# A change to a kernel

A Trainium2 kernel in raw Bass for eight cores. Each change is traced through the code before it is run; then its result is given, and at the end why.

## The inputs

From the reference program:

~~~python
D_MODEL = 2048
BATCH = 8
SEQ = 2048
DEPTH = 1
SSM_WIDTH = D_MODEL // 2
SSM_GROUP = 16
SSM_GROUPS = SSM_WIDTH // SSM_GROUP
SSM_STATE = 64
DT_MIN = 1e-3
DT_MAX = 1e-1
CONV_WIDTH = D_MODEL // 2
CONV_K = 3
D_FF = 5504
EPS = 1e-6
IN_COLS = SSM_WIDTH + 3 * CONV_WIDTH + 2 * D_MODEL
kernel_name = "hybrid_s5_shortconv_macaron_block"
def setup_inputs(seed: int = 0) -> dict:
    key = jax.random.key(seed)
    ks = jax.random.split(key, 32)
    f32 = jnp.float32
    D, F, W, CW, G, N, C = D_MODEL, D_FF, SSM_WIDTH, CONV_WIDTH, SSM_GROUPS, SSM_STATE, SSM_GROUP
    def nrm(k, shape, scale):
        return jax.random.normal(k, shape, f32) * scale
    def gain(k, n):
        return 1.0 + 0.02 * jax.random.normal(k, (n,), f32)
    return {
        "x": jax.random.normal(ks[0], (BATCH, SEQ, D), f32),
        "ffn1_norm": gain(ks[1], D),
        "ffn1_w_gate": nrm(ks[2], (D, F), D ** -0.5),
        "ffn1_w_up": nrm(ks[3], (D, F), D ** -0.5),
        "ffn1_w_down": nrm(ks[4], (F, D), F ** -0.5),
        "mix_norm": gain(ks[5], D),
        "w_in": nrm(ks[6], (D, IN_COLS), D ** -0.5),
        "ssm_lambda_re": -0.5 + 0.01 * jax.random.normal(ks[7], (G, N), f32),
        "ssm_lambda_im": math.pi * jnp.broadcast_to(jnp.arange(N, dtype=f32), (G, N))
                         + 0.01 * jax.random.normal(ks[8], (G, N), f32),
        "ssm_log_dt": jax.random.uniform(ks[9], (G,), f32, math.log(DT_MIN), math.log(DT_MAX)),
        "ssm_b_re": nrm(ks[10], (G, N, C), (2 * C) ** -0.5),
        "ssm_b_im": nrm(ks[11], (G, N, C), (2 * C) ** -0.5),
        "ssm_c_re": nrm(ks[12], (G, C, N), N ** -0.5),
        "ssm_c_im": nrm(ks[13], (G, C, N), N ** -0.5),
        "ssm_d": nrm(ks[14], (W,), 1.0),
        "ssm_w_glu": nrm(ks[15], (W, W), W ** -0.5),
        "ssm_b_glu": nrm(ks[16], (W,), 0.01),
        "ssm_w_out": nrm(ks[17], (W, D), W ** -0.5),
        "conv_w": nrm(ks[18], (CONV_K, CW), CONV_K ** -0.5),
        "conv_b": nrm(ks[19], (CW,), 0.01),
        "conv_w_out": nrm(ks[20], (CW, D), CW ** -0.5),
        "w_o": nrm(ks[21], (D, D), D ** -0.5),
        "ffn2_norm": gain(ks[22], D),
        "ffn2_w_gate": nrm(ks[23], (D, F), D ** -0.5),
        "ffn2_w_up": nrm(ks[24], (D, F), D ** -0.5),
        "ffn2_w_down": nrm(ks[25], (F, D), F ** -0.5),
        "final_norm": gain(ks[26], D),
    }
~~~

## The kernel

This version passes the check below. Parts that the changes do not touch are left out, as marked.

~~~python
import numpy as np
import concourse.bass as bass
import concourse.mybir as mybir
from concourse.bass_utils import run_bass_kernel_spmd
F32 = mybir.dt.float32
BF16 = mybir.dt.bfloat16
AF = mybir.ActivationFunctionType
ALU = mybir.AluOpType
D = 2048
S = 2048
ND = D // 128
FF = 5504
NF = FF // 128
CH = 1024
NCH = S // CH
L = 8
NM = CH // L
W = 1024
G = 64
TWO_PI = float(2 * np.pi)
MAGIC = 12582912.0
C_G1, C_GM, C_G2, C_CW, C_CB, C_SD, C_BG, C_SC2PI, C_GF = 0, 16, 32, 48, 72, 80, 88, 96, 97
WT = 2048
NB = 16
SWB = 4 * 192 + 4 * 128 + 4 * 256
SWI = 4 * 192
TBM = NM + 1
NSLOT = 6
I_R, I_INIT, I_LAST, I_COSL, I_SINL, I_T6, I_T7 = range(7)
LEAD = 3
NNB = 5
FGROUPS = ((0, 14), (14, 14), (28, 15))
HALF = 7
HROWS = ((0, 0), (1, 0), (0, 1), (1, 1))
DROWS = ((0, 0), (0, 1), (1, 0), (1, 1))
class Unit:
    def __init__(self, uid, kind, c, n, nk, loads, rows, info):
        self.uid, self.kind, self.c, self.n, self.nk, self.loads, self.rows, self.info = uid, kind, c, n, nk, loads, rows, info
        self.bank = {}
        self.seven = False
def work_order():
    steps, loads, side, units = [], [], [], []
# ... lines 43 to 45 left out
    def weight(*src):
        loads.append(src)
        return len(loads) - 1
    def tick(n=1):
        for _ in range(n):
            for g in list(side):
                try:
                    next(g)
                except StopIteration:
                    side.remove(g)
    def drain():
        while side:
            tick()
    def unit(kind, c, n, nk, srcs, rows, **info):
        u = Unit(len(units), kind, c, n, nk, [weight(*s) for s in srcs], rows, info)
        units.append(u)
        return u
    def part(u, k):
        u.bank[k] = rot["n"] % rot["banks"]
        rot["n"] += 1
        steps.append(("mm", u, k))
        steps.append(("ep", u, k))
    def whole(u, after=None):
        for k in range(4):
            part(u, k)
            tick()
    def finish(u):
        steps.append(("w", u, "P4"))
        steps.append(("c", u, "c12"))
        if u.kind == "gu":
            steps.append(("c", u, "m1"))
        else:
            steps.append(("c", u, "r21"))
        steps.append(("c", u, "c21"))
        if u.kind == "gu":
            steps.append(("c", u, "m0"))
            pair(u)
        late["unit"] = None
    def pair(u):
        if u.info.get("pair") is not None:
            steps.append(("at", u.info["s"], u.info["g"], u.info["pair"]))
    def stored(u, i):
        if u.kind == "dn":
            steps.append(("h_store", u, i))
            home[u.c, 2 * u.n + i] = (u.info["slot"], i, u.uid)
    def seven(u, nxt, first_done=False, early=None, ahead=None):
        u.seven = True
        u.info["set"] = late["n"] % 2
        late["n"] += 1
        p = late["unit"]
        if not first_done:
            steps.append(("w", u, "P1"))
            steps.append(("c", u, "t1"))
        if early is not None:
            early.info["set"] = late["n"] % 2
            steps.append(("w", early, "P1"))
            steps.append(("c", early, "t1"))
        if ahead is not None:
            ahead(0)
        if p is not None and p.kind == "dn":
            for q in ("r22", "c22", "x", "r12", "c12", "r21"):
                steps.append(("c", p, q))
            stored(p, 0)
        elif p is not None:
            steps.append(("c", p, "c12"))
            steps.append(("s", u, 3))
            steps.append(("c", p, "m1"))
            steps.append(("s", u, 4))
        tick()
        steps.append(("w", u, "P6"))
        steps.append(("c", u, "t2"))
        if p is not None:
            steps.append(("w", p, "P4"))
            steps.append(("c", p, "c21"))
            if p.kind == "gu":
                steps.append(("c", p, "m0"))
                pair(p)
        if ahead is not None:
            ahead(1)
        if p is not None:
            stored(p, 1)
        tick()
        if nxt is not None:
            steps.append(("s", nxt, 1))
        steps.append(("w", u, "P5"))
        steps.append(("c", u, "t5"))
        if nxt is not None:
            steps.append(("s", nxt, 2))
        tick()
        steps.append(("w", u, "P2"))
        if u.kind == "dn":
            if nxt is not None:
                steps.append(("s", nxt, 3))
                steps.append(("s", nxt, 4))
        else:
            steps.append(("c", u, "x"))
            if nxt is not None and nxt.info.get("first") and nxt.kind == "dn":
                steps.append(("s", nxt, 3))
                steps.append(("s", nxt, 4))
        steps.append(("w", u, "P7"))
        if u.kind != "dn":
            steps.append(("c", u, "c22"))
        tick()
        steps.append(("w", u, "P3"))
        late["unit"] = u
    def begin_seven(u):
        late["sums"].extend([("s", u, k) for k in (1, 2, 3, 4)])
        late["sums"] = None
    def norm_load(tag, c, d):
        steps.append(("a_load", tag, c, d, home.get((c, d))))
    def rows_load(tag, c, d):
        k = rot["nb"]
        rot["nb"] += 1
        steps.append(("n_load", tag, c, d, k, home.get((c, d))))
        return k
    def apply(tag, c, gcol):
        for d in range(NNB):
            norm_load(tag, c, d)
        yield
        yield
        for d in range(ND):
            steps.append(("n_apply", tag, d, gcol))
            if d + NNB < ND:
                norm_load(tag, c, d + NNB)
            if d >= 8 and tag in (1, 4, 5):
                steps.append(("ut", tag, d - 8))
            yield
            if d % 2:
                yield
    def first_sums(prepare):
        for _ in range(22):
            yield
        for _ in prepare:
            pass
        for j in range(8):
            steps.append(("ut", 0, j))
            yield
    def x_stat(c):
        ks = [rows_load("x%d" % c, c, d) for d in range(2)]
# ... lines 185 to 195 left out
    def final_rows():
        for d in range(ND):
            k = rows_load("f", 0, d)
            yield
            yield
            yield
            yield
            steps.append(("f_out", d, k))
            yield
            yield
# ... lines 206 to 233 left out
    def then(*gens):
        for g in gens:
            for _ in g:
                yield
    def rows_units(s, us, last, scale, src_x, nxt):
        for u in us:
            u.info.update(scale=scale, last=last, tag=s + 2, slot=(u.n if u.kind == "wo" else rot["h"]) % 3, final=last and s == 5)
            rot["h"] += 1
        ahead = nxt if nxt is not None else iter(())
        def load(u, i):
            steps.append(("h_load", u, i, None if src_x else home[u.c, 2 * u.n + i]))
        for u in us[:2]:
            load(u, 0)
            load(u, 1)
        for k, u in enumerate(us):
            for p in range(4):
                part(u, p)
                next(ahead, None)
                if p % 2:
                    i = p // 2
                    if not u.info["final"]:
                        steps.append(("h_store", u, i))
                        home[u.c, 2 * u.n + i] = (u.info["slot"], i, u.uid)
                    if last:
                        steps.append(("h_sq", u, i))
                    if k + 2 < len(us):
                        load(us[k + 2], i)
                tick()
                if k == len(us) - 1 and p == 1:
                    late["sums"] = []
                    steps.append(late["sums"])
        for _ in ahead:
            pass
    def rows_seven(s, us, src_x, nxt):
        for u in us:
            u.info.update(scale=0.5, last=False, tag=s + 2, slot=rot["h"] % 3, final=False)
            rot["h"] += 1
        def load(u, i):
            steps.append(("h_load", u, i, None if src_x else home[u.c, 2 * u.n + i]))
        load(us[0], 0)
        load(us[0], 1)
        for k, u in enumerate(us):
            n1 = us[k + 1] if k + 1 < len(us) else None
            seven(u, n1 or nxt, first_done=(k == 1), early=us[1] if k == 0 else None, ahead=None if n1 is None else (lambda i, n1=n1: load(n1, i)))
# ... lines 278 to 316 left out
    def mixer(s, c, nxt):
        todo = {}
        def at(u, *st):
            todo.setdefault(u, []).append(st)
# ... lines 321 to 347 left out
        if c + 1 < NCH:
            steps.append(("carry",))
        gates = []
        rot["banks"] = 6
        def gate(i):
            gates.append(unit("ga", c, i, 8, (("gate", 2 * i), ("gate", 2 * i + 1)), HROWS, s=s, end=(i == 15)))
        gate(0)
        for k in range(4):
            part(gates[0], k)
        for mp in range(4):
            w = weight("glu", mp)
            for q in range(2):
                for h in range(2):
                    steps.append(("glu", c, 2 * mp + q, h, w, q, 6 + rot["z"] % 2))
                    rot["z"] += 1
        woc = weight("oc", 0)
        for i in range(1, 17):
            if i < 16:
                gate(i)
                nwoc = weight("oc", i)
                for k in range(4):
                    part(gates[i], k)
            for h in range(2):
                for q in range(2):
                    steps.append(("zz", c, i - 1, h, q, woc, 6 + rot["z"] % 2))
                    rot["z"] += 1
                steps.append(("merge", c, i - 1, h))
            woc = nwoc
        ds = [unit("wo", c, p, 8, (("wo", 2 * p), ("wo", 2 * p + 1)), DROWS, first=(p == 0), s=s) for p in range(8)]
        rows_units(s, ds, True, 1.0, False, apply(*nxt))
    steps.append(("begin",))
    for d in range(ND):
        steps.append(("b_load", 0, d))
    for d in range(ND):
# ... lines 382 to 400 left out
    for st in steps:
        flat.extend(st if isinstance(st, list) else [st])
    return flat, loads, units
class Known:
    def __init__(self, before):
        self.before = before
        self.now = {}
        self.n = {}
    def add(self, name, step, key):
        self.n[name] = self.n.get(name, 0) + step
        assert (name, key) not in self.now, (name, key)
        self.now[name, key] = self.n[name]
        return step
    def val(self, name, key):
        return 1 if self.before is None else self.before[name, key]
def build():
    return build_pass(build_pass(None)[1])[0]
def build_pass(before):
    nc = bass.Bass("TRN2", target_bir_lowering=False)
    known = Known(before)
    ORDER, LOADS, UNITS = work_order()
    sem = {}
    def sm(name):
        if name not in sem:
            sem[name] = nc.alloc_semaphore(name=name)
        return sem[name]
    def one(name, *key):
        return known.add(name, 1, key)
    def dma(name, *key):
        return known.add(name, 16, key)
    def at(name, *key):
        return known.val(name, key)
    for name in ("pe", "act", "dve"):
        sm(name)
    def din(name, shape, dt=F32):
        return nc.dram_tensor(name, list(shape), dt, kind="ExternalInput").ap()
    def dscr(name, shape, dt):
        return nc.dram_tensor(name, list(shape), dt, kind="Internal").ap()
# ... lines 439 to 455 left out
    out = nc.dram_tensor("out", [NCH, D, CH], F32, kind="ExternalOutput").ap()
# ... lines 457 to 463 left out
    SBB = (nc.sbuf_base + 63) // 64 * 64
    SBE = nc.sbuf_usable_end
    nc.sbuf_tensor("fence", [128, SBE - SBB - 64], mybir.dt.uint8).__enter__()
    def size(shape, dt):
        n = 2 if dt == BF16 else 4
        for s_ in shape[1:]:
            n *= s_
        return (n + 31) // 32 * 32
    def buf(name, shape, dt, off):
        assert off % 32 == 0 and SBB + off + size(shape, dt) <= SBE, (name, off)
        return nc.alloc_sbuf_tensor_at(name, list(shape), dt, offset=SBB + off)
    class Heap:
        def __init__(self, off, end):
            self.off, self.end = off, end
        def __call__(self, name, shape, dt=F32):
            t = buf(name, shape, dt, self.off)
            self.off += size(shape, dt)
            assert self.off <= self.end, (name, self.off, self.end)
            return t
    pb = [nc.psum_tensor("pb%d" % i, [128, 512], F32).__enter__() for i in range(8)]
    O_U = 0
    O_UX = O_U + 32768
    O_RING = O_UX + 24576
    O_S = O_RING + NSLOT * 4096
    O_T = O_S + 12288
    O_C = O_T + 16384
# ... lines 490 to 498 left out
    O_R = const.off
    O_END = SBE - SBB
    uT = buf("uT", [128, ND, CH], BF16, O_U)
    ring = [buf("ring%d" % i, [128, WT], BF16, O_RING + 4096 * i) for i in range(NSLOT)]
    tmp = [buf("tmp%d" % k, [128, 512], F32, O_T + 2048 * k) for k in range(8)]
# ... lines 504 to 507 left out
    O_HB = O_R + 53248
# ... lines 509 to 519 left out
    TB = [mh("TB%d" % k, [128, 2, 4, TBM]) for k in range(2)]
    a1 = mh("a1_", [128, 4, NM])
    a2 = mh("a2_", [128, 4, NM])
    Z = [mh("Z%d" % k, [128, 4, TBM]) for k in range(2)]
    W1 = [mh("W1_%d" % k, [128, 4, NM], BF16) for k in range(2)]
    W2 = [mh("W2_%d" % k, [128, 4, NM], BF16) for k in range(2)]
    ysb = [mh("ysb%d" % k, [128, 4, NM]) for k in range(2)]
    yre = mh("yre", [128, CH])
    v32 = mh("v32", [128, CH])
    mv = Heap(mh.off, O_END)
    vst = [mv("vst%d" % k, [128, CH]) for k in range(2)]
    zt = buf("zt", [128, 10, NM], F32, mh.off)
    ms = Heap(O_S, O_T)
    vbf = [ms("vbf%d" % k, [128, CH], BF16) for k in range(2)]
    cacc = [ms("cacc%d" % k, [128, CH]) for k in range(2)]
    ya2 = buf("ya2", [128, 8, CH], BF16, O_R + 32768)
    mg = buf("mg", [128, 16, CH], BF16, O_R + 49152)
    hbM = [[buf("hbm%d%d" % (q, i), [128, CH], F32, O_R + 4096 * (2 * q + i)) for i in range(2)] for q in range(3)]
    sqM = buf("sqm", [128, CH], F32, O_R + 32768)
# ... lines 539 to 541 left out
    dt_, ld_, th, ph, t0, t1, t2, fre, fim = [hh(n + "_s", [128, G]) for n in ("dt", "ld", "th", "ph", "t0", "t1", "t2", "fre", "fim")]
# ... lines 543 to 545 left out
    CK = hh("CK", [128, G, 16])
# ... lines 547 to 570 left out
    def smv(i):
        return sml[:, i, :]
    def col(k):
        return vec[:, k:k + 1]
    def gsl(b):
        return slice(4 * b, 4 * b + 4)
    def hcols(h):
        return slice(512 * h, 512 * h + 512)
    def hrow(u, i):
        if u.info["final"] and 2 * u.n + i < 14:
            return hfin[2 * u.n + i]
        return hin(u, i)
    def hin(u, i):
        return (hbM if u.kind == "wo" else hbF)[u.info["slot"]][i]
    def hsem(u, i):
        return "%d%d" % (u.info["slot"], i)
    NBOF = {}
    for st in ORDER:
        if st[0] == "n_load":
            NBOF[st[4]] = nbF[st[4] % 2]
    UBY = {}
    for u in UNITS:
        UBY[u.kind, u.c, u.info["s"], u.info.get("g", 0), u.n] = u
    GU_END = {u.info["s"]: u for u in UNITS if u.kind in ("gu", "ga") and u.info["end"]}
    BEFORE, in_slot = {}, {}
    for u in UNITS:
        if u.kind in ("dn", "wo"):
            BEFORE[u.uid] = in_slot.get(u.info["slot"])
            in_slot[u.info["slot"]] = u
    CONV_END = {c: UBY["bb", c, 2 + c, 0, 3] for c in range(NCH)}
    ZRING = {}
    for st in ORDER:
# ... lines 603 to 606 left out
    FREED = dict(ZRING)
# ... lines 608 to 610 left out
    FIRST7 = {}
    for st in ORDER:
        if st[0] == "w":
            FIRST7.setdefault((st[1].kind, st[1].info["s"], st[1].info.get("g", 0), st[2]), st[1].uid)
    def gu_done(u):
        return ("w", u.uid, "P4") if u.seven else ("mm", u.uid, 3)
    def is_first(u, p):
        return FIRST7[u.kind, u.info["s"], u.info.get("g", 0), p] == u.uid
    def bank(u, p):
        return 3 * u.info["set"] + {"P1": 0, "P2": 0, "P6": 1, "P7": 1, "P4": 1, "P5": 2, "P3": 2}[p]
    def pe_program(e):
        bank_free = {}
        def wait_bank(k):
            if k in bank_free:
                e.wait_ge(sem[bank_free[k][0]], at(*bank_free[k]))
        def wait_weight(w):
            e.wait_ge(sm("ring%d" % (w % NSLOT)), 16 * (w // NSLOT + 1))
        def stat_mm(tag, h, b):
            wait_bank(b)
            e.matmul(pb[b][:], ones[:], acc[:, hcols(h)], start=True, stop=True).then_inc(sem["pe"], one("pe", "stat", tag, h))
            bank_free[b] = ("act", "root", tag, h)
        e.wait_ge(sem["dve"], at("dve", "cst"))
        for st in ORDER:
            k0 = st[0]
            if k0 == "mm":
# ... lines 636 to 650 left out
                elif u.kind == "dn":
                    nk = u.info["nf"]
                    if u.info["first"] and k == 0:
                        f0 = FGROUPS[u.info["g"]][0]
                        for ul in UNITS:
                            if ul.kind == "gu" and ul.info["s"] == u.info["s"] and ul.info["end"] and f0 <= ul.n < f0 + nk:
                                e.wait_ge(sem["dve"], at("dve", "mul", ul.uid, 0 if ul.seven else 1))
                    rhs = act
                else:
                    if u.info["first"] and k == 0:
                        e.wait_ge(sem["dve"], at("dve", "merge", u.c, 15, 1))
                    rhs = mg
                for kc in range(nk):
                    ins = e.matmul(pb[b][:], ring[wn % NSLOT][:, kc * 128:(kc + 1) * 128], rhs[:, kc, hcols(h)], start=(kc == 0), stop=(kc == nk - 1))
                ins.then_inc(sem["pe"], one("pe", "mm", u.uid, k))
                on_act = {"gu": i == 0, "v": True, "cv": i == 0, "bb": False, "ga": True, "dn": False, "wo": False}[u.kind]
                bank_free[b] = ("act" if on_act else "dve", "ep", u.uid, k)
            elif k0 == "w":
# ... lines 669 to 675 left out
                left = {"P1": row[0], "P2": row[0][:, half], "P3": sums[2], "P4": row[1][:, half], "P5": sums[0], "P6": sums[1], "P7": row[1]}[p]
                wait_bank(bk)
                if p == "P1":
                    wait_weight(u.loads[0])
                elif p == "P4":
                    wait_weight(u.loads[1])
                elif p in ("P3", "P5", "P6", "P7"):
                    e.wait_ge(sem["dve"], at("dve", "s", u.uid, {"P3": 4, "P5": 1, "P6": 2, "P7": 3}[p]))
                if u.kind == "dn" and is_first(u, p):
                    if p == "P1":
# ... lines 686 to 688 left out
                        e.wait_ge(sem["dve"], at("dve", "at", s, u.info["g"], HALF - 1))
                elif u.kind == "gu" and is_first(u, p) and (u.info["g"] == 0 or (s == 0 and u.info["g"] == 1)):
                    if p == "P1" and s:
                        e.wait_ge(sem["dve"], at("dve", "n_apply", s, ND - 1))
                    elif p == "P6":
                        e.wait_ge(sem["dve"], at("dve", "ut", s, 7))
                for kc in range(kh):
                    rhs = {"P1": full[:, kc, lo], "P2": full[:, kh + kc, lo], "P3": full[:, kh + kc, hi], "P4": t4_[:, kc, :], "P5": t1_[:, kc, :], "P6": t2_[:, kc, :], "P7": full[:, kc, hi]}[p]
                    ins = e.matmul(pb[bk][:], left[:, kc * 128:(kc + 1) * 128], rhs, start=(kc == 0 and p not in ("P2", "P4")), stop=(kc == kh - 1), skip_group_check=(p in ("P2", "P4")))
                ins.then_inc(sem["pe"], one("pe", "w", u.uid, p))
                reader = {"P1": "t1", "P2": "x", "P6": "t2", "P7": "c22", "P4": "c21", "P5": "t5", "P3": "c12"}[p]
                bank_free[bk] = ("act" if p == "P1" or (p == "P2" and u.kind == "gu") else "dve", "c", u.uid, reader)
            elif k0 == "b_stat":
                h = st[1]
                e.wait_ge(sem["dve"], at("dve", "b_acc", h))
                stat_mm(0, h, 6 + h)
            elif k0 in ("stat", "t_stat"):
                tag = 7 if k0 == "t_stat" else st[1]
# ... lines 707 to 781 left out
    def act_program(e):
        def root(tag, h, b):
            e.wait_ge(sem["pe"], at("pe", "stat", tag, h))
            e.activation(out=rstd[:, hcols(h)], in_=pb[b][:], func=AF.Sqrt, scale=1.0 / D, bias=cst[:, 0:1]).then_inc(sem["act"], one("act", "root", tag, h))
        def square(tag, d, src, sq):
            if d == 0:
                if tag:
                    e.wait_ge(sem["pe"], at("pe", "stat", tag - 1, 1))
                e.activation(out=acc[:], in_=src[:], func=AF.Square).then_inc(sem["act"], one("act", "sq", tag, d))
            else:
                if d > 1:
                    e.wait_ge(sem["dve"], at("dve", "acc", tag, d - 1))
                e.activation(out=sq[:], in_=src[:], func=AF.Square).then_inc(sem["act"], one("act", "sq", tag, d))
        e.wait_ge(sm("vec"), at("vec"))
        e.wait_ge(sem["dve"], at("dve", "cst"))
        tcount = {}
        for st in ORDER:
            k0 = st[0]
            if k0 == "ep":
                _, u, k = st
                i, h = u.rows[k]
                if u.kind == "gu" and i == 0:
                    t = SGT[u.uid, h]
                    e.wait_ge(sem["pe"], at("pe", "mm", u.uid, k))
                    if t in tcount:
                        e.wait_ge(sem["dve"], at(*tcount[t]))
                    elif u.uid < 6:
                        e.wait_ge(sem["dve"], at("dve", "b_acc", 1))
                    e.activation(out=tmp[t][:], in_=pb[u.bank[k]][:], func=AF.Silu).then_inc(sem["act"], one("act", "ep", u.uid, k))
                    tcount[t] = ("dve", "mul", u.uid, h)
                elif u.kind == "v":
                    e.wait_ge(sem["pe"], at("pe", "mm", u.uid, k))
                    if h == 0 and u.n:
                        e.wait_ge(sm("vst%d" % i), at("vst%d" % i, u.c, 2 * u.n - 2 + i))
                        e.wait_ge(sem["dve"], at("dve", "vbf", u.c, 2 * u.n - 2 + i))
                    elif h == 0:
                        e.wait_ge(sem["dve"], at("dve", "acc", u.info["s"] + 1, ND - 1))
                        for q in range(3):
                            for r in range(2):
                                nm = "hs%d%d" % (q, r)
                                e.wait_ge(sm(nm), at(nm, *HS_END[u.info["s"] - 1][q, r]))
                    e.activation(out=vst[i][:, hcols(h)], in_=pb[u.bank[k]][:], func=AF.Copy).then_inc(sem["act"], one("act", "ep", u.uid, k))
                elif u.kind == "cv":
                    if i == 0:
                        t = SGT[u.uid, h]
                        e.wait_ge(sem["pe"], at("pe", "mm", u.uid, k))
                        if t in tcount:
                            e.wait_ge(sem["dve"], at(*tcount[t]))
                        e.activation(out=tmp[t][:], in_=pb[u.bank[k]][:], func=AF.Copy).then_inc(sem["act"], one("act", "ep", u.uid, k))
                        tcount[t] = ("dve", "ep", u.uid, k + 1)
                    elif h == 1:
                        cb, c = u.n, u.c
                        e.wait_ge(sem["dve"], at("dve", "ep", u.uid, 3))
                        if c == 0:
                            e.wait_ge(sem["dve"], at("dve", "ztpad", cb))
                        else:
                            e.activation(out=zt[:, 0:2, 0], in_=zcar[:, cb, :], func=AF.Copy).then_inc(sem["act"], one("act", "zc_in", c, cb))
                        e.activation(out=zt[:, 0:2, 1:NM], in_=zt[:, L:L + 2, 0:NM - 1], func=AF.Copy).then_inc(sem["act"], one("act", "z_pad", c, cb))
                        if c + 1 < NCH:
                            e.activation(out=zcar[:, cb, :], in_=zt[:, L:L + 2, NM - 1], func=AF.Copy).then_inc(sem["act"], one("act", "zc_out", c, cb))
                        if cb >= 2:
                            ub = UBY["bb", c, u.info["s"], 0, cb // 2 - 1]
                            e.wait_ge(sem["dve"], at("dve", "ep", ub.uid, 3))
                        zf = zt[:].rearrange("p a b -> p (a b)")
                        e.activation(out=cacc[cb % 2][:], in_=zf[:, 2 * NM:10 * NM], func=AF.Identity, scale=col(C_CW + 16 + cb), bias=col(C_CB + cb)).then_inc(sem["act"], one("act", "cacc", c, cb))
                elif u.kind == "ga":
                    t = 4 * (u.n % 2) + 2 * i + h
                    e.wait_ge(sem["pe"], at("pe", "mm", u.uid, k))
                    if u.n >= 2:
                        e.wait_ge(sem["dve"], at("dve", "merge", u.c, u.n - 2, h))
                    elif t in tcount:
                        e.wait_ge(sem["dve"], at(*tcount[t]))
                    e.activation(out=tmp[t][:], in_=pb[u.bank[k]][:], func=AF.Sigmoid).then_inc(sem["act"], one("act", "ep", u.uid, k))
                    tcount[t] = ("dve", "merge", u.c, u.n, h)
            elif k0 == "c":
                _, u, q = st
                z = u.info["set"]
                if q == "t1":
                    e.wait_ge(sem["pe"], at("pe", "w", u.uid, "P1"))
                    if z in tcount:
                        e.wait_ge(sem["dve"], at(*tcount[z]))
                    e.activation(out=tmp[z][:], in_=pb[bank(u, "P1")][:], func=AF.Copy).then_inc(sem["act"], one("act", "c", u.uid, "t1"))
                    tcount[z] = ("dve", "c", u.uid, "t2")
                    tcount[2 + z] = ("dve", "c", u.uid, "c21" if u.kind == "gu" else "r21")
                    tcount[4] = ("dve", "c", u.uid, "c12" if u.kind == "gu" else "r12")
                elif q == "x" and u.kind == "gu":
                    e.wait_ge(sem["pe"], at("pe", "w", u.uid, "P2"))
                    if 5 in tcount:
                        e.wait_ge(sem["dve"], at(*tcount[5]))
                    e.activation(out=tmp[5][:], in_=pb[bank(u, "P2")][:], func=AF.Silu).then_inc(sem["act"], one("act", "c", u.uid, "x"))
                    tcount[5] = ("dve", "c", u.uid, "m0")
                elif q == "c12" and u.kind == "gu":
                    e.wait_ge(sem["dve"], at("dve", "c", u.uid, "c12"))
                    e.activation(out=tmp[6][:], in_=tmp[6][:], func=AF.Silu).then_inc(sem["act"], one("act", "c", u.uid, "sg1"))
                    tcount[6] = ("dve", "c", u.uid, "m1")
                    tcount[7] = ("dve", "c", u.uid, "m0")
            elif k0 == "h_sq":
                _, u, i = st
                d = 2 * u.n + i
                e.wait_ge(sem["dve"], at("dve", "ep", u.uid, 2 * i + 1))
                square(u.info["tag"], d, hrow(u, i), sqM if u.kind == "wo" else sqF)
            elif k0 == "x_sq":
# ... lines 884 to 886 left out
            elif k0 == "b_sq":
# ... lines 888 to 891 left out
                else:
                    n = 15 * h + d - 1
                    if n >= 4:
                        e.wait_ge(sem["dve"], at("dve", "b_add", n - 4))
                    e.activation(out=tmp[n % 4][:], in_=xs[d][:, hcols(h)], func=AF.Square).then_inc(sem["act"], one("act", "b_sq", h, d))
            elif k0 == "b_stat":
                root(0, st[1], 6 + st[1])
# ... lines 899 to 981 left out
    def dve_program(e):
        def prev(*key):
            e.wait_ge(sem["dve"], at("dve", *key))
        def tt(out_, a, b, op, *key):
            return e.tensor_tensor(out=out_, in0=a, in1=b, op=op).then_inc(sem["dve"], one("dve", *key))
        def ts(out_, a, s1, s2, op0, op1, *key):
            return e.tensor_scalar(out=out_, in0=a, scalar1=s1, scalar2=s2, op0=op0, op1=op1).then_inc(sem["dve"], one("dve", *key))
        def recip(tag):
            for h in range(2):
                e.wait_ge(sem["act"], at("act", "root", tag, h))
                e.reciprocal(out=rstd[:, hcols(h)], in_=rstd[:, hcols(h)]).then_inc(sem["dve"], one("dve", "rstd", tag, h))
        def add_square(tag, d, sq):
            if d == 0:
                known.now["dve", ("acc", tag, 0)] = known.n["dve"]
                return
            e.wait_ge(sem["act"], at("act", "sq", tag, d))
            if d > 1:
                prev("acc", tag, d - 1)
            tt(acc[:], acc[:], sq[:], ALU.add, "acc", tag, d)
# ... lines 1001 to 1003 left out
        for st in ORDER:
            k0 = st[0]
            if k0 == "ep":
# ... lines 1007 to 1019 left out
                elif u.kind in ("dn", "wo"):
                    hl = "hl" + hsem(u, i)
                    e.wait_ge(sem["pe"], at("pe", "mm", u.uid, k))
                    e.wait_ge(sm(hl), at(hl, u.uid))
                    e.scalar_tensor_tensor(out=hrow(u, i)[:, hcols(h)], in0=pv[:], scalar=u.info["scale"], in1=hin(u, i)[:, hcols(h)], op0=ALU.mult, op1=ALU.add).then_inc(sem["dve"], one("dve", "ep", u.uid, k))
                elif u.kind == "v":
                    if h == 1:
                        cb = 2 * u.n + i
                        e.wait_ge(sem["act"], at("act", "ep", u.uid, k))
                        if u.n:
                            e.wait_ge(sm("vbf%d" % i), at("vbf%d" % i, u.c, cb - 2))
                        elif i == 0:
                            for q in range(3):
                                for r in range(2):
                                    nm = "hs%d%d" % (q, r)
                                    e.wait_ge(sm(nm), at(nm, *HS_END[u.info["s"] - 1][q, r]))
                        e.tensor_copy(out=vbf[i][:], in_=vst[i][:]).then_inc(sem["dve"], one("dve", "vbf", u.c, cb))
                elif u.kind == "cv" and i == 1:
                    c, cb = u.c, u.n
                    e.wait_ge(sem["pe"], at("pe", "mm", u.uid, k))
                    e.wait_ge(sem["act"], at("act", "ep", u.uid, k - 1))
                    if h == 0 and cb:
                        prev("cv0", c, cb - 1)
                    elif h == 0:
                        for q in range(2):
                            e.wait_ge(sm("vst%d" % q), at("vst%d" % q, c, 6 + q))
                            e.wait_ge(sm("vbf%d" % q), at("vbf%d" % q, c, 6 + q))
                    zd = zt[:, 2 + 4 * h:6 + 4 * h, :].rearrange("p a b -> p (a b)")
                    tt(zd, pv[:], tmp[SGT[u.uid, h]][:], ALU.mult, "ep", u.uid, k)
# ... lines 1049 to 1058 left out
                elif u.kind == "bb":
                    cb = 2 * u.n + i
                    e.wait_ge(sem["pe"], at("pe", "mm", u.uid, k))
                    prev("cv0", u.c, cb)
                    tt(yb[:, cb, hcols(h)], pv[:], cacc[cb % 2][:, hcols(h)], ALU.mult, "ep", u.uid, k)
            elif k0 == "s":
                _, u, q = st
                kh = u.info.get("nf", 16) // 2
                a11, a12 = [ring[u.loads[0] % NSLOT][:, r * kh * 128:(r + 1) * kh * 128] for r in range(2)]
                a21, a22 = [ring[u.loads[1] % NSLOT][:, r * kh * 128:(r + 1) * kh * 128] for r in range(2)]
                s1, s2, s4 = [t[:, 0:kh * 128] for t in wS[u.info["set"]]]
                if q == 1:
                    for i in range(2):
                        e.wait_ge(sm("ring%d" % (u.loads[i] % NSLOT)), 16 * (u.loads[i] // NSLOT + 1))
                    if u.info["s"] == 0 and u.info["g"] == 1 and u.kind == "gu" and u.info["pos"] == 0:
                        e.wait_ge(sm("Osb1"), at("Osb1", NB - 1))
                        for k in range(2):
                            e.wait_ge(sm("tq%d" % k), at("tq%d" % k, NB - 2 + k))
                    if u.info["before"] is not None:
# ... lines 1078 to 1087 left out
            elif k0 in ("at", "ut"):
# ... lines 1089 to 1100 left out
                        ul = UBY["gu", GC[st[1]], st[1], st[2], FGROUPS[st[2]][0] + p]
                        prev("mul", ul.uid, 0)
                        prev("mul", ul.uid, 1)
                tt(t1_[:, j, :], b12, b11, ALU.subtract, k0 + "1", *key)
                prev(k0 + "1", *key)
                tt(t2_[:, j, :], b22, t1_[:, j, :], ALU.subtract, k0 + "2", *key)
                tt(b12, b22, b12, ALU.subtract, k0 + "3", *key)
                prev(k0 + "2", *key)
                tt(t4_[:, j, :], b21, t2_[:, j, :], ALU.subtract, k0, *key)
            elif k0 == "c":
                _, u, q = st
                z = u.info["set"]
                t1_, t2_, t5_, sg0, g1, cc = tmp[z], tmp[2 + z], tmp[4], tmp[5], tmp[6], tmp[7]
                prod = {"t2": "P6", "t5": "P5", "x": "P2", "c22": "P7", "c12": "P3", "c21": "P4"}.get(q)
                if prod is not None and not (q == "x" and u.kind == "gu"):
                    e.wait_ge(sem["pe"], at("pe", "w", u.uid, prod))
                    pv = pb[bank(u, prod)]
                if q == "t2":
                    e.wait_ge(sem["act"], at("act", "c", u.uid, "t1"))
                    tt(t2_[:], pv[:], t1_[:], ALU.add, "c", u.uid, "t2")
                elif q == "t5":
                    prev("c", u.uid, "t2")
                    tt(t5_[:], pv[:], t2_[:], ALU.add, "c", u.uid, "t5")
                elif q == "t1":
                    pass
                elif u.kind == "gu":
                    pos = u.info["pos"]
                    if q == "c22":
                        prev("c", u.uid, "t5")
                        tt(cc[:], pv[:], t5_[:], ALU.add, "c", u.uid, "c22")
                    elif q == "c12":
                        prev("c", u.uid, "t5")
# ... lines 1133 to 1266 left out
                tt(ya2[:, m, hcols(h)], ya[:, m, hcols(h)], tmp[4 + (2 * m + h) % 4][:], ALU.mult, "glumul", c, m, h)
            elif k0 == "zz":
                _, c, i, h, q, wn, b = st
                ug = UBY["ga", c, 2 + c, 0, i]
                t = tmp[4 * (i % 2) + 2 * q + h]
                e.wait_ge(sem["pe"], at("pe", "zz", c, i, h, q))
                e.wait_ge(sem["act"], at("act", "ep", ug.uid, ug.rows.index((q, h))))
                tt(t[:], pb[b][:], t[:], ALU.mult, "zz", c, i, h, q)
            elif k0 == "merge":
                _, c, i, h = st
                prev("zz", c, i, h, 1)
                k = 4 * (i % 2) + h
                tt(mg[:, i, hcols(h)], tmp[k][:], tmp[k + 2][:], ALU.add, "merge", c, i, h)
# ... lines 1280 to 1430 left out
        def wait_home(where):
            q, i, uid = where
            nm = "hs%d%d" % (q, i)
            e.wait_ge(sm(nm), at(nm, uid))
        for st in ORDER:
# ... lines 1436 to 1621 left out
    SGT = {}
    k = 0
    for u in UNITS:
        if u.kind in ("gu", "cv") and not u.seven:
# ... lines 1626 to 1628 left out
    GC = {u.info["s"]: u.c for u in UNITS}
    in_set = {}
    for st in ORDER:
# ... lines 1632 to 1634 left out
    HS_END, MIXU = {}, {}
    for u in UNITS:
        if u.kind in ("dn", "wo") and u.info["last"]:
# ... lines 1638 to 1650 left out
    def cols(v, n):
        return np.ascontiguousarray(np.asarray(v, f32).reshape(n, 128).T)
    def tilesA(w, m=128):
        k, n = w.shape
        return np.ascontiguousarray(w.reshape(k // 128, 128, n // m, m).transpose(2, 1, 0, 3).reshape(n // m, 128, (k // 128) * m))
# ... lines 1656 to 1711 left out
_NC_CACHE = {}
# ... lines 1713 to 1725 left out
def kernel(**inputs):
    return run(inputs, 8).astype(np.float32)
~~~

## The check

Each version is built for the chip and then run in the instruction-level simulator with its race detector on. The run must end, and the outputs must be finite and agree with the reference within bounds. A version can fail by a data race, a semaphore race, a deadlock, NaN or inf, wrong values, a read of memory that it has not written, or a refusal by the build. The simulator fills memory that was never written with NaN and refuses most reads of bytes that still belong to an earlier tile. The race detector takes semaphore waits and drains, with what follows from them, as order. Queue order serves between TensorE's matmuls and transposes, except in the row-tile case below; on another engine it does not order a compute instruction's write after an earlier compute instruction's read, whatever the distance. It also counts as data races, when nothing orders them, two engines on one PSUM bank and 32-partition quadrant, reads included; two matmuls from different row tiles of one tiling mode into one bank and quadrant; and two Pool instructions in which different Q7 cores both read or both write the same 16 partitions, the cores being counted from each operand's start partition. A wait on an engine's compute instruction covers its earlier compute instructions. Most reads of SBUF or PSUM bytes last written under another tensor's name are refused, padding included.

## Change 1, to the kernel above

~~~diff
--- before.py
+++ after.py
@@ -74,8 +74,6 @@
         steps.append(("c", u, "c12"))
         if u.kind == "gu":
             steps.append(("c", u, "m1"))
-        else:
-            steps.append(("c", u, "r21"))
         steps.append(("c", u, "c21"))
         if u.kind == "gu":
             steps.append(("c", u, "m0"))
@@ -109,7 +107,8 @@
         elif p is not None:
             steps.append(("c", p, "c12"))
             steps.append(("s", u, 3))
-            steps.append(("c", p, "m1"))
+            if p.kind == "gu":
+                steps.append(("c", p, "m1"))
             steps.append(("s", u, 4))
         tick()
         steps.append(("w", u, "P6"))
@@ -167,7 +166,7 @@
             steps.append(("n_apply", tag, d, gcol))
             if d + NNB < ND:
                 norm_load(tag, c, d + NNB)
-            if d >= 8 and tag in (1, 4, 5):
+            if d >= 8:
                 steps.append(("ut", tag, d - 8))
             yield
             if d % 2:
@@ -351,27 +350,39 @@
         rot["banks"] = 6
         def gate(i):
             gates.append(unit("ga", c, i, 8, (("gate", 2 * i), ("gate", 2 * i + 1)), HROWS, s=s, end=(i == 15)))
+        def sums(u, ks):
+            for k in ks:
+                steps.append(("s", u, k))
         gate(0)
-        for k in range(4):
-            part(gates[0], k)
+        gate(1)
+        sums(gates[0], (1, 2, 3, 4))
+        for j in range(8):
+            steps.append(("ut3", s, j))
+        seven(gates[0], None)
+        finish(gates[0])
         for mp in range(4):
             w = weight("glu", mp)
             for q in range(2):
                 for h in range(2):
                     steps.append(("glu", c, 2 * mp + q, h, w, q, 6 + rot["z"] % 2))
                     rot["z"] += 1
+            sums(gates[1], (mp + 1,))
         woc = weight("oc", 0)
         for i in range(1, 17):
             if i < 16:
-                gate(i)
+                if i < 15:
+                    gate(i + 1)
                 nwoc = weight("oc", i)
-                for k in range(4):
-                    part(gates[i], k)
+                seven(gates[i], None)
+            else:
+                finish(gates[15])
             for h in range(2):
                 for q in range(2):
                     steps.append(("zz", c, i - 1, h, q, woc, 6 + rot["z"] % 2))
                     rot["z"] += 1
                 steps.append(("merge", c, i - 1, h))
+                if i < 15:
+                    sums(gates[i + 1], (h + 1,))
             woc = nwoc
         ds = [unit("wo", c, p, 8, (("wo", 2 * p), ("wo", 2 * p + 1)), DROWS, first=(p == 0), s=s) for p in range(8)]
         rows_units(s, ds, True, 1.0, False, apply(*nxt))
@@ -529,6 +540,7 @@
     mv = Heap(mh.off, O_END)
     vst = [mv("vst%d" % k, [128, CH]) for k in range(2)]
     zt = buf("zt", [128, 10, NM], F32, mh.off)
+    ex = [buf("ex%d" % k, [128, 512], F32, O_R + 81920 + 2048 * k) for k in range(4)]
     ms = Heap(O_S, O_T)
     vbf = [ms("vbf%d" % k, [128, CH], BF16) for k in range(2)]
     cacc = [ms("cacc%d" % k, [128, CH]) for k in range(2)]
@@ -614,6 +626,8 @@
             FIRST7.setdefault((st[1].kind, st[1].info["s"], st[1].info.get("g", 0), st[2]), st[1].uid)
     def gu_done(u):
         return ("w", u.uid, "P4") if u.seven else ("mm", u.uid, 3)
+    def gate_tile(u, i, h):
+        return 4 * (u.n % 2) + 2 * i + h
     def is_first(u, p):
         return FIRST7[u.kind, u.info["s"], u.info.get("g", 0), p] == u.uid
     def bank(u, p):
@@ -692,12 +706,17 @@
                         e.wait_ge(sem["dve"], at("dve", "n_apply", s, ND - 1))
                     elif p == "P6":
                         e.wait_ge(sem["dve"], at("dve", "ut", s, 7))
+                elif u.kind == "ga" and is_first(u, p):
+                    if p == "P6":
+                        e.wait_ge(sem["dve"], at("dve", "ut", s, 7))
+                    elif p == "P7":
+                        e.wait_ge(sem["dve"], at("dve", "ut3", s, 7))
                 for kc in range(kh):
                     rhs = {"P1": full[:, kc, lo], "P2": full[:, kh + kc, lo], "P3": full[:, kh + kc, hi], "P4": t4_[:, kc, :], "P5": t1_[:, kc, :], "P6": t2_[:, kc, :], "P7": full[:, kc, hi]}[p]
                     ins = e.matmul(pb[bk][:], left[:, kc * 128:(kc + 1) * 128], rhs, start=(kc == 0 and p not in ("P2", "P4")), stop=(kc == kh - 1), skip_group_check=(p in ("P2", "P4")))
                 ins.then_inc(sem["pe"], one("pe", "w", u.uid, p))
                 reader = {"P1": "t1", "P2": "x", "P6": "t2", "P7": "c22", "P4": "c21", "P5": "t5", "P3": "c12"}[p]
-                bank_free[bk] = ("act" if p == "P1" or (p == "P2" and u.kind == "gu") else "dve", "c", u.uid, reader)
+                bank_free[bk] = ("act" if p == "P1" or (p == "P2" and u.kind != "dn") else "dve", "c", u.uid, reader)
             elif k0 == "b_stat":
                 h = st[1]
                 e.wait_ge(sem["dve"], at("dve", "b_acc", h))
@@ -844,19 +863,29 @@
                             e.wait_ge(sem["dve"], at("dve", "ep", ub.uid, 3))
                         zf = zt[:].rearrange("p a b -> p (a b)")
                         e.activation(out=cacc[cb % 2][:], in_=zf[:, 2 * NM:10 * NM], func=AF.Identity, scale=col(C_CW + 16 + cb), bias=col(C_CB + cb)).then_inc(sem["act"], one("act", "cacc", c, cb))
-                elif u.kind == "ga":
-                    t = 4 * (u.n % 2) + 2 * i + h
-                    e.wait_ge(sem["pe"], at("pe", "mm", u.uid, k))
-                    if u.n >= 2:
-                        e.wait_ge(sem["dve"], at("dve", "merge", u.c, u.n - 2, h))
-                    elif t in tcount:
-                        e.wait_ge(sem["dve"], at(*tcount[t]))
-                    e.activation(out=tmp[t][:], in_=pb[u.bank[k]][:], func=AF.Sigmoid).then_inc(sem["act"], one("act", "ep", u.uid, k))
-                    tcount[t] = ("dve", "merge", u.c, u.n, h)
             elif k0 == "c":
                 _, u, q = st
                 z = u.info["set"]
-                if q == "t1":
+                if u.kind == "ga":
+                    if q == "t1":
+                        e.wait_ge(sem["pe"], at("pe", "w", u.uid, "P1"))
+                        e.wait_ge(sem["dve"], at(*tcount["ex", u.c]) if u.n else at("dve", "cv0", u.c, 7))
+                        e.activation(out=ex[0][:], in_=pb[bank(u, "P1")][:], func=AF.Copy).then_inc(sem["act"], one("act", "c", u.uid, "t1"))
+                        tcount["ex", u.c] = ("dve", "c", u.uid, "t2")
+                    elif q == "x":
+                        t = gate_tile(u, 0, 0)
+                        e.wait_ge(sem["pe"], at("pe", "w", u.uid, "P2"))
+                        if t in tcount:
+                            e.wait_ge(sem["dve"], at(*tcount[t]))
+                        e.activation(out=tmp[t][:], in_=pb[bank(u, "P2")][:], func=AF.Sigmoid).then_inc(sem["act"], one("act", "c", u.uid, "x"))
+                        for i in range(2):
+                            for h in range(2):
+                                tcount[gate_tile(u, i, h)] = ("dve", "merge", u.c, u.n, h)
+                    elif q in ("c12", "c21", "c22"):
+                        t = tmp[gate_tile(u, int(q[1]) - 1, int(q[2]) - 1)]
+                        e.wait_ge(sem["dve"], at("dve", "c", u.uid, q))
+                        e.activation(out=t[:], in_=t[:], func=AF.Sigmoid).then_inc(sem["act"], one("act", "c", u.uid, "s" + q))
+                elif q == "t1":
                     e.wait_ge(sem["pe"], at("pe", "w", u.uid, "P1"))
                     if z in tcount:
                         e.wait_ge(sem["dve"], at(*tcount[z]))
@@ -1068,6 +1097,9 @@
                 a21, a22 = [ring[u.loads[1] % NSLOT][:, r * kh * 128:(r + 1) * kh * 128] for r in range(2)]
                 s1, s2, s4 = [t[:, 0:kh * 128] for t in wS[u.info["set"]]]
                 if q == 1:
+                    if u.kind == "ga" and u.n < 2:
+                        for i in range(2):
+                            e.wait_ge(sm("vbf%d" % i), at("vbf%d" % i, u.c, 6 + i))
                     for i in range(2):
                         e.wait_ge(sm("ring%d" % (u.loads[i] % NSLOT)), 16 * (u.loads[i] // NSLOT + 1))
                     if u.info["s"] == 0 and u.info["g"] == 1 and u.kind == "gu" and u.info["pos"] == 0:
@@ -1104,15 +1136,23 @@
                 tt(t1_[:, j, :], b12, b11, ALU.subtract, k0 + "1", *key)
                 prev(k0 + "1", *key)
                 tt(t2_[:, j, :], b22, t1_[:, j, :], ALU.subtract, k0 + "2", *key)
-                tt(b12, b22, b12, ALU.subtract, k0 + "3", *key)
+                if k0 == "at" or st[1] not in (2, 3):
+                    tt(b12, b22, b12, ALU.subtract, k0 + "3", *key)
                 prev(k0 + "2", *key)
                 tt(t4_[:, j, :], b21, t2_[:, j, :], ALU.subtract, k0, *key)
+            elif k0 == "ut3":
+                _, s, j = st
+                if j == 0:
+                    e.wait_ge(sem["pe"], at("pe", "mm", CONV_END[s - 2].uid, 3))
+                tt(uT[:, j, 512:1024], uT[:, 8 + j, 512:1024], uT[:, j, 512:1024], ALU.subtract, "ut3", s, j)
             elif k0 == "c":
                 _, u, q = st
                 z = u.info["set"]
                 t1_, t2_, t5_, sg0, g1, cc = tmp[z], tmp[2 + z], tmp[4], tmp[5], tmp[6], tmp[7]
+                if u.kind == "ga":
+                    t1_, t2_, t5_ = ex[0], ex[1 + z], ex[3]
                 prod = {"t2": "P6", "t5": "P5", "x": "P2", "c22": "P7", "c12": "P3", "c21": "P4"}.get(q)
-                if prod is not None and not (q == "x" and u.kind == "gu"):
+                if prod is not None and not (q == "x" and u.kind != "dn"):
                     e.wait_ge(sem["pe"], at("pe", "w", u.uid, prod))
                     pv = pb[bank(u, prod)]
                 if q == "t2":
@@ -1123,6 +1163,11 @@
                     tt(t5_[:], pv[:], t2_[:], ALU.add, "c", u.uid, "t5")
                 elif q == "t1":
                     pass
+                elif u.kind == "ga":
+                    if q != "x":
+                        t = tmp[gate_tile(u, int(q[1]) - 1, int(q[2]) - 1)]
+                        prev("c", u.uid, "t2" if q == "c21" else "t5")
+                        tt(t[:], pv[:], (t2_ if q == "c21" else t5_)[:], ALU.add, "c", u.uid, q)
                 elif u.kind == "gu":
                     pos = u.info["pos"]
                     if q == "c22":
@@ -1270,7 +1315,7 @@
                 ug = UBY["ga", c, 2 + c, 0, i]
                 t = tmp[4 * (i % 2) + 2 * q + h]
                 e.wait_ge(sem["pe"], at("pe", "zz", c, i, h, q))
-                e.wait_ge(sem["act"], at("act", "ep", ug.uid, ug.rows.index((q, h))))
+                e.wait_ge(sem["act"], at("act", "c", ug.uid, (("x", "sc12"), ("sc21", "sc22"))[q][h]))
                 tt(t[:], pb[b][:], t[:], ALU.mult, "zz", c, i, h, q)
             elif k0 == "merge":
                 _, c, i, h = st
~~~

### Trace

1. The diff, in order.
- `finish`: the `r21` step goes for every unit that is not "gu".
- `seven`: the late unit's `m1` only if it is "gu"; `s 3` and `s 4` of the new unit stay.
- `apply`: `ut` for tags 2 and 3 as well, writing the t1/t2/t4 tiles.
- `mixer`: `gate(1)` moves ahead of the glu weights; gates run as `seven`; `sums` and `ut3` steps are added. The order of ring loads (6 slots) changes.
- `ex`: four [128,512] F32 tiles at O_R+81920.
- PE: first-use waits for "ga" P6 and P7; P2's reader is ACT.
- ACT: "ga" t1, x and three in-place sigmoids replace the `ep` branch.
- DVE: vbf waits in `s 1`, `ut3`, "ga" combine steps, new wait keys in `zz`.

2. Products. P2 accumulates on P1's bank and P4 on P7's. C11 = P1+P2 (`x`), C12 = P3+t5, C21 = P7+P4+t2, C22 = P7+t5. `gate_tile` is 4*(n%2)+2i+h, the index `zz` uses, and `(("x","sc12"),("sc21","sc22"))[q][h]` names the right sigmoid. The values are consistent.

3. `ut3` overwrites uT[j, 512:1024] with b22-b12. Could a convolution matmul still read it? `e.wait_ge(sem["pe"], at("pe","mm",CONV_END[s-2].uid,3))` covers the earlier PE instructions. P7 waits for `ut3` 7, P6 for `ut` 7, and P5 and P4 follow on PE. P3 reads rows 8 to 15 only. This closes.

4. Sums over vbf and cacc. The O_S region is 12288 bytes: two sets of three 2048-byte sums, or vbf 4096 plus cacc 8192. The vbf stores are waited for in `s 1`. The cacc reads by the "bb" epilogue are on DVE, where queue order does not order a later write. The wS layout and the parity of `late["n"]` depend partly on omitted lines. If gate 0 takes the first set with contiguous tiles, s1 and s2 fall on vbf; s4 needs s2, so a DVE wait for it covers the earlier reads. This stays open only in the omitted lines.

5. Are `ex` tiles reused too soon? ex[0]: ACT t1 of n waits for t2 of n-1, its reader. ex[1+z]: the last reader is c21 of n-2, which comes after t2 of n-1 on DVE, so the t1 chain does not cover it. P6 of n does: its bank was last P4's of n-2, and `bank_free` names that c21. ex[3]: c12 of n-1 is issued before t2 of n, and t5 waits for t2. These close. What else lies at O_R+81920 is partly left out.

6. Gate tiles written by DVE. c22 of n overwrites a tile that merge(n-2) read. merge(n-2) comes before seven(n), and `prev("c", u.uid, "t5")` covers it. For n = 0, t2 waits for ACT's t1, which covers earlier ACT reads.

7. Are sums duplicated or missing? Gate 0 gets 1 to 4 outright; gate 1 gets mp+1 for mp = 0..3, and `finish(gates[0])` has set the late unit to None, so seven(1) adds none. Gate 2 gets 1 and 2 after merge 0, then 3 and 4 inside seven(2). Gate 15 gets 1 and 2 at i = 14. No key repeats in `Known.add`.

8. Ring loads. `unit` calls `weight` at once, so indices relative to gate 0 are: G0 = 0,1; G1 = 2,3; glu 0..3 = 4,5,6,7; oc0 = 8; then at i = 1 G2 = 9,10 and oc1 = 11; at i = 2 G3 = 12,13 and oc2 = 14. The slot is the index modulo 6 up to a fixed shift, so load w reuses the slot of w-6.
- 6 and 7 follow 0 and 1: gate 0 is finished before the glu steps. Good.
- 8 follows 2 (G1's row 0): last used by P2 and s4 of gate 1, before zz 0. Good.
- 9 follows 3: G2's first row takes the slot of G1's second row.

9. When is load 3 last read? P4 of gate 1 has left operand `row[1][:, half]`, the A22 half, which DVE also names in `ring[u.loads[1] % NSLOT]`. The sums copy S1, S2 and S4, not A22. At i = 1, seven(1) ends with P3 and leaves P4 to the next `seven`. In seven(2), at i = 2, the order is `("w", u, "P1")`, then `("w", u, "P6")`, then `("w", p, "P4")`.

10. Can P4 of gate 1 run before load 9? P1 of gate 2 begins with `wait_weight(u.loads[0])`, a wait for load 9. PE takes its stream in order, so P4 of gate 1 stays behind it. DVE meets load 9 as well: `sums(gates[2], (1,))` comes after merge 0 and waits for both rings. Load 9 cannot overwrite slot 3 until P4 of gate 1 has read it. The cycle is: P1 of gate 2 waits for load 9, load 9 for P4 of gate 1, and P4 stands behind P1 on PE. No other step carries that P4, since `finish` is called only for gates 0 and 15.

11. Is this only the start-up, or a miscount? Later gates have three loads each: G4 = 15,16 follow 9,10. Load 9 is done in seven(2), and load 10 by P4 of gate 2 in seven(3), before the sums of gate 4 at the end of i = 3. The steady state works. Only the four glu loads plus oc0 between G1 and G2 put G2's first row exactly six after G1's second.

12. The issuing code for ring loads and the three lines filling `FREED` are left out. A release that did not wait for P4 would be a data race instead. `gu_done` shows P4 treated as a seven unit's end, which agrees with a correct release.

13. Weighing. The arithmetic, PSUM banks and temporaries hold as far as printed. The ring cycle at gate 2 of the first mixer does not depend on the schedule, given a release that protects the slot. The forecast is a deadlock, with a race on the ring slot as the lesser alternative.

Verdict before the run: it deadlocks (chance of passing: 6 in 100).

### Result

The version deadlocked.

~~~text
DeadlockException: Deadlock detected!
simulate(): machine quiescent with 5 timeline(s) still parked — deadlock:
  Core 0: PL waits for PE, PE waits for PL.
  Core 0: PL is stuck at I-42487 (EventSemaphore, just before kernel.py:1666): pe (Sem100) is 994 and must be >= 997. PE I-11462 (Matmult, kernel.py:716) would add 1, but comes 8 instructions after I-11454, where PE is stuck; 1408 more instructions would add to it.
  Core 0: PE is stuck at I-11454 (EventSemaphore, just before kernel.py:716): ring3 (Sem107) is 816 and must be >= 832. PL I-42488 (DMACopy, kernel.py:1666) would add 16, but comes 1 instruction after I-42487, where PL is stuck; 71 more instructions would add to it.
  Core 0: DVE is stuck at I-35188 (EventSemaphore, just before kernel.py:1015): ring3 (Sem107) is 816 and must be >= 832. PL I-42488 (DMACopy, kernel.py:1666) would add 16, but comes 1 instruction after I-42487, where PL is stuck; 71 more instructions would add to it.
  Core 0: ACT is stuck at I-28270 (EventSemaphore, just before kernel.py:873): pe (Sem100) is 994 and must be >= 995. PE I-11462 (Matmult, kernel.py:716) would add 1, but comes 8 instructions after I-11454, where PE is stuck; 1408 more instructions would add to it.
  Core 0: SP is stuck at I-44323 (EventSemaphore, just before kernel.py:1498): pe (Sem100) is 994 and must be >= 1153. PE I-11462 (Matmult, kernel.py:716) would add 1, but comes 8 instructions after I-11454, where PE is stuck; 1408 more instructions would add to it.
~~~

## Trying a fix

Step 10 found it: PE's `ring3` wait for 832 is P1 of gate 2 awaiting load 9, whose PL issue awaits `pe` 997. P1, P6 and P4 make 995, 996, 997. ACT awaits 995. Gate 1's P4 must therefore precede gate 2's P1.

~~~diff
--- before.py
+++ after.py
@@ -375,4 +375,6 @@
                 nwoc = weight("oc", i)
                 seven(gates[i], None)
+                if i == 1:
+                    finish(gates[1])
             else:
                 finish(gates[15])
@@ -384,4 +386,6 @@
                 if i < 15:
                     sums(gates[i + 1], (h + 1,))
+            if i == 1:
+                sums(gates[2], (3, 4))
             woc = nwoc
         ds = [unit("wo", c, p, 8, (("wo", 2 * p), ("wo", 2 * p + 1)), DROWS, first=(p == 0), s=s) for p in range(8)]
~~~

P4 of gate 1 now precedes every wait for load 9. Since `finish` clears the late unit, `seven` on gate 2 adds no sums; the second edit supplies 3 and 4 once. Later gates keep their deferred P4, released before their slots' next sums. Both mixers get this order. The remaining risk is a hidden race in the unprinted `wS` layout, or over `cacc`, or an overlap of `ex`; the ring order itself recounts cleanly. Chance of passing: 73 in 100.

The patched version passed the check.

The run confirms that the cycle is gone and that no race shows behind it; the patched version was not run on a chip. The patch cures the fault. It gives up gate 1's deferred P4, c12 and c21, once per mixer. "Gate 1's P4 must therefore precede gate 2's P1" is too strong: allocating gate 1's weights after the four glu loads puts load 9 on a glu load's slot instead. Neither hunk was tested alone.

## Why change 1 failed

The deciding rule is that of in-order streams over a ring of six slots: a load can be awaited only where the last use of the load six before it does not stand behind that wait. It comes from the code and the message. Before the change a gate's four products ran whole, before the next gate's weights were awaited. On a chip (not run) the failing version's waits would never be met; the Trainium skill's hang page lists unsatisfiable waits as a cause.

The trace in hindsight. Steps 8 to 10 decided it, and they hold. Step 5 is too general in one place: at n = 2, `finish(gates[0])` emits c21 of gate 0 before `seven(gates[1])`, so that c21 comes before t2 of gate 1 and the t1 chain does cover it; the step's conclusion stands.

Step 12 rested on left-out release lines and on `gu_done`. Pool's wait for a `pe` count that only P4 of gate 1 completes bears out a release that waits for P4, so the lesser alternative, a race on the slot, is out. Step 4 (the wS layout) and step 5 (other tenants at O_R+81920) also rested on left-out lines; the patched version keeps those parts and passed in the simulator.

To carry over. When a unit's last matmul is postponed into the next unit and weights are allocated ahead in a rotating ring, write out the load indices modulo the slot count. Check that no load awaited before the postponed matmul takes the slot which that matmul still reads, or stands in the issuing queue behind a load that takes it.
